# A change to a kernel

A Trainium2 kernel in raw Bass for eight cores. Each change is traced through the code before it is run; then its result is given, and at the end why.

## The inputs

From the reference program:

~~~python
D_MODEL = 1024
BATCH = 8
SEQ = 2048
DEPTH = 4
N_MIXERS = 3
N_A_LAYERS = (DEPTH + 2) // 3
N_B_LAYERS = (DEPTH + 1) // 3
N_C_LAYERS = DEPTH // 3
A_CHUNK = 128
A_GROUPS = 8
A_WIDTH = 3 * D_MODEL
A_GROUP_DIM = A_WIDTH // A_GROUPS
B_WIDTH = D_MODEL
B_WINDOWS = (2, 4, 8, 16)
B_GROUPS = len(B_WINDOWS)
B_GROUP_DIM = B_WIDTH // B_GROUPS
C_WIDTH = D_MODEL
C_KERNEL = 31
MLP_HIDDEN = 4 * D_MODEL
EPS = 1e-6
kernel_name = "interleaved_gmlp_pool_conformer_trunk"
def setup_inputs(seed: int = 0) -> dict:
    key = jax.random.key(seed)
    ks = iter(jax.random.split(key, 32))
    def nrm(shape, scale):
        return jax.random.normal(next(ks), shape, jnp.float32) * scale
    def gain(shape, noise=0.05):
        return 1.0 + nrm(shape, noise)
    na, nb, nc = N_A_LAYERS, N_B_LAYERS, N_C_LAYERS
    return {
        "x": nrm((BATCH, SEQ, D_MODEL), 1.0),
        "norm_mix": gain((DEPTH, D_MODEL)),
        "norm_mlp": gain((DEPTH, D_MODEL)),
        "norm_final": gain((D_MODEL,)),
        "a_w_in": nrm((na, D_MODEL, 2 * A_WIDTH), D_MODEL ** -0.5),
        "a_b_in": nrm((na, 2 * A_WIDTH), 0.01),
        "a_vn_g": gain((na, A_WIDTH)),
        "a_vn_b": nrm((na, A_WIDTH), 0.01),
        "a_w_s": nrm((na, A_GROUPS, A_CHUNK, A_CHUNK), A_CHUNK ** -0.5),
        "a_b_s": gain((na, A_GROUPS, A_CHUNK), 0.1),
        "a_w_out": nrm((na, A_WIDTH, D_MODEL), A_WIDTH ** -0.5),
        "b_w_in": nrm((nb, D_MODEL, B_WIDTH), D_MODEL ** -0.5),
        "b_w_grp": nrm((nb, B_GROUPS, B_GROUP_DIM, B_GROUP_DIM), B_GROUP_DIM ** -0.5),
        "b_b_grp": nrm((nb, B_GROUPS, B_GROUP_DIM), 0.01),
        "b_scale": gain((nb, B_WIDTH), 0.1),
        "b_w_out": nrm((nb, B_WIDTH, D_MODEL), B_WIDTH ** -0.5),
        "c_w_in": nrm((nc, D_MODEL, 2 * C_WIDTH), D_MODEL ** -0.5),
        "c_w_dw": nrm((nc, C_KERNEL, C_WIDTH), C_KERNEL ** -0.5),
        "c_b_dw": nrm((nc, C_WIDTH), 0.01),
        "c_ln_g": gain((nc, C_WIDTH)),
        "c_ln_b": nrm((nc, C_WIDTH), 0.01),
        "c_w_out": nrm((nc, C_WIDTH, D_MODEL), C_WIDTH ** -0.5),
        "m_w1": nrm((DEPTH, D_MODEL, MLP_HIDDEN), D_MODEL ** -0.5),
        "m_w2": nrm((DEPTH, MLP_HIDDEN, D_MODEL), MLP_HIDDEN ** -0.5),
    }
~~~

## The kernel

This version passes the check below. Parts that the changes do not touch are left out, as marked.

~~~python
import numpy as np
from contextlib import ExitStack
import concourse.bass as bass
import concourse.mybir as mybir
from concourse.bass_utils import run_bass_kernel_spmd
F32 = mybir.dt.float32
F32R = mybir.dt.float32r
BF16 = mybir.dt.bfloat16
AF = mybir.ActivationFunctionType
ALU = mybir.AluOpType
DSIZE = {F32: 4, F32R: 4, BF16: 2}
D = 1024
KC = 8
AW = 3072
ACJ = 24
HID = 4096
EPS = 1e-6
# ... lines 18 to 46 left out
def build_pvec(inp):
    pv = np.zeros((128, NPCOL), dtype=np.float32)
    def put(name, v):
        c = _cols(v)
        pv[:, PCOLS[name]:PCOLS[name] + c.shape[1]] = c
# ... lines 52 to 60 left out
    put("b_scale", inp["b_scale"][0])
    pv[:, PCOLS["c_mask"]:PCOLS["c_mask"] + 8] = np.arange(128)[:, None] % 8 == np.arange(8)[None, :]
# ... lines 63 to 68 stand in the diff
        self.lo, self.hi = lo, hi
        self.w = set()
        self.r = set()
        self.subs = []
        self.dead = False
        if lo is not None:
            keep = []
            for o in Res.live:
                if o.lo < hi and lo < o.hi:
                    self.r |= o.used()
                    o.kill()
                    if o.lo < lo:
                        keep.append(Res._rest(o, o.lo, lo))
                    if o.hi > hi:
                        keep.append(Res._rest(o, hi, o.hi))
                else:
                    keep.append(o)
            keep.append(self)
            Res.live = keep
    def used(self):
        u = self.w | self.r
        for x in self.subs:
            u |= x.used()
        return u
    def kill(self):
        self.dead = True
        for x in self.subs:
            x.kill()
    @staticmethod
    def _rest(o, lo, hi):
        n = Res()
        n.lo, n.hi, n.r, n.dead = lo, hi, o.used(), True
        return n
    def split(self, n):
        l = []
        for _ in range(n):
            x = Res()
            x.w, x.r = set(self.w), set(self.r)
            l.append(x)
        self.subs += l
        return l
class Lazy:
    def __init__(self, bank, f):
        self.bank, self.f = bank, f
    def get(self):
        return self.f(self.bank.phys)
class Bank(Res):
    def __init__(self):
        super().__init__()
        self.refs = []
        self.phys = None
    def v(self, f=lambda t: t[:]):
        return Lazy(self, f)
def _r(a):
    return a.get() if isinstance(a, Lazy) else a
def I(_method, *args, **kwargs):
# ... lines 125 to 130 stand in the diff
class Sched:
    ENGS = ("pe", "act", "dve", "pool", "sp")
# ... lines 133 to 143 left out
    def op(self, eng, fns, rd=(), wr=(), cost=0.1, dma=None, nbytes=0, table=None, after=(), tag="", port=False):
# ... lines 145 to 147 left out
        o.i, o.eng, o.fns, o.cost, o.dma, o.nbytes, o.table, o.tag = len(self.ops), eng, fns, cost, dma, nbytes, table, tag
        o.port = port or (eng == "pool" and dma is None)
# ... lines 150 to 186 left out
        order = {e: [] for e in self.ENGS}
# ... lines 188 to 277 left out
        self.order = order
        self.total = max(o.end for o in ops)
    def emit(self, block, banks):
# ... lines 281 to 331 left out
        def play(eng):
            def body(e):
# ... lines 334 to 337 left out
                for lst, o in plan[eng]:
# ... lines 339 to 345 left out
                    o.fns[-1](e).then_inc(sems[o.pos], 1 if o.dma is None else 16)
# ... lines 347 to 359 left out
def c_pe(n, cols=512):
    return n * (cols * 0.4167 + 1.5) * 1e-3 if cols >= 256 else n * 0.06
# ... lines 362 to 375 stand in the diff
    NT = S // 512
    nc = bass.Bass("TRN2", target_bir_lowering=False)
    es = ExitStack()
    Res.live = []
    sc = Sched(nc, es)
    kinds = sorted(set(l % 3 for l in layers))
    dram = {}
    def din(name, shape):
        dram[name] = nc.dram_tensor(name, list(shape), F32, kind="ExternalInput").ap()
# ... lines 385 to 396 left out
    if 2 in kinds:
# ... lines 398 to 400 left out
        din("c_b_dw", (D,))
        din("c_w_out", (1, 2, 128, 4096))
# ... lines 403 to 409 stand in the diff
    used = {}
    def place(name, shape, dt, off, nres):
        used[name] = used.get(name, 0) + 1
# ... lines 413 to 416 left out
    def pers(name, shape, dt, nres=1):
        t, rs, size = place(name, shape, dt, cur[0], nres)
        cur[0] += (size + 31) // 32 * 32
        return t, rs
    X_OFF = cur[0]
    xT, x_r = pers("xT", (128, KC, S), F32, KC * NT)
    x_part = {}
    def xr(kc, tt, cs=slice(0, 512)):
        return x_part[(kc, tt, cs.start)] if cs.stop - cs.start < 512 else x_r[kc * NT + tt]
# ... lines 426 to 430 left out
    pv, (pv_res,) = pers("pv", (128, NPCOL), F32)
    onesr, (onesr_res,) = pers("onesr", (128, 128), F32R)
# ... lines 433 to 440 stand in the diff
        sqb.append((t, nc.alloc_sbuf_tensor_at(f"sqr{i}", [128, 512], F32R, offset=r.lo), r))
    sacc, (sacc_r,) = pers("sacc", (128, 512), F32)
    acc1, (acc1_r,) = pers("acc", (128, 512), F32R)
    rsb = [pers(f"rs{i}", (128, 512), F32) for i in range(2)]
    Z0 = cur[0]
    def zone(name, shape, dt, off, nres=1):
        return place(name, shape, dt, Z0 + off, nres)[:2]
    def xzone(name, shape, dt, off, nres=1):
# ... lines 449 to 452 left out
    last_load = [None]
    w_ops = []
    def take_slot():
        i = ring_n[0] % NSLOT
        ring_n[0] += 1
        return ring[i]
    def load_w(name, idx, blk, view, after=(), parts=1):
        a, b = view
        t, r, key = take_slot()
        n = a * b // parts
        rs = r.split(parts) if parts > 1 else [r]
        for i in range(parts):
            last_load[0] = sc.op("pool", I("dma_start", out=t[:, i * n:(i + 1) * n], in_=dram[name][idx, blk, :, i * n:(i + 1) * n],
                                           max_dma_last_dim=8192), wr=[rs[i]], cost=0.95,
                                 dma=key if i == 0 else sc.dma_key(f"{name}_{idx}_{blk}_{i}"), nbytes=512 * n, after=after[i] if parts > 1 and after else after, tag="load")
            w_ops.append(last_load[0])
        return t[:, 0:a * b].rearrange("p (a b) -> p a b", a=a), rs if parts > 1 else r
    def sp_dma(name, out, in_, rd=(), wr=(), nbytes=0, after=()):
        return sc.op("sp", I("dma_start", out=out, in_=in_), rd=rd, wr=wr, cost=0.06, dma=sc.dma_key(name),
                     nbytes=nbytes, after=after, tag=name)
    sp_dma("params", pv[:], dram["pvec"], wr=[pv_res], nbytes=128 * NPCOL * 4)
    first_x = []
    def load_x(tt, qs=range(4), after=()):
# ... lines 476 to 481 left out
        for tt in range(1, NT):
            load_x(tt)
    sc.op("dve", I("memset", onesf[:], 1.0), wr=[onesf_res])
    sc.op("dve", I("tensor_scalar", out=onesr[:], in0=onesf[:], scalar1=1.0 / D, scalar2=None, op0=ALU.mult),
          rd=[onesf_res], wr=[onesr_res])
# ... lines 487 to 509 stand in the diff
              rd=rd + [eps_res], wr=wr, cost=c_act(n), table="lnexp", tag="ln")
        sc.op("act", I("activation", out=out, in_=out, func=AF.Exp, scale=-0.5), wr=wr, cost=c_act(n), table="lnexp", tag="exp")
# ... lines 512 to 514 left out
    def warm(n, after=()):
        bk = Bank()
        sc.op("pe", [MM(bk.v(lambda t: t[:, 0:128]), sel[:], sel[:], True, True) for _ in range(n)], rd=[sel_res], wr=[bk], cost=c_pe(n, 128),
              after=after, tag="warm")
    def rms(tt, dst=None, mode="pool", cs=slice(0, 512), after=()):
# ... lines 520 to 523 left out
        bk = Bank()
# ... lines 525 to 550 left out
    def scale_x(kc, tt, gcol, out, wr, eng):
        if eng == "act":
            return sc.op("act", I("activation", out=out, in_=xs(kc, tt), func=AF.Copy, scale=pv[:, gcol + kc:gcol + kc + 1]),
                  rd=[xr(kc, tt), pv_res], wr=wr, cost=c_act(), tag="xg")
# ... lines 555 to 659 stand in the diff
            self.gcol = PCOLS[f"norm_mix{l}"]
            self.bucol, self.vgcol, self.vbcol = PCOLS[f"a_bu{ia}"], PCOLS[f"a_vng{ia}"], PCOLS[f"a_vnb{ia}"]
            self.h = [None] * NT
# ... lines 663 to 671 stand in the diff
            wmb, (wmb_r,) = self.wmb = zone("a_wmb", (128, 8, 128), BF16, SM_OFF + 12 * KB)
            ws, (ws_r,) = zone("a_ws", (128, 8, 128), F32, off)
# ... lines 674 to 680 left out
            for half in range(2):
# ... lines 682 to 684 left out
                for cj in range(half * 12, half * 12 + 12):
                    g = cj // 3
                    j = g - half * 4
# ... lines 688 to 700 stand in the diff
                xv_r = [Res(X_OFF + vp * 4 * S + 4096 + c * 1024, X_OFF + vp * 4 * S + 5120 + c * 1024) for c in range(4) for vp in range(6)]
            def vr(tt, c, vp):
# ... lines 703 to 866 left out
            for tt in range(NT):
                if not first or tt not in (pair or (0,)):
                    for vp in range(6):
# ... lines 870 to 877 stand in the diff
                USP(tt)
# ... lines 879 to 881 left out
                elif pair and tt == 1:
                    load_x(2, (3,), after=last_sp)
# ... lines 884 to 889 stand in the diff
        def __init__(self, l):
            self.gcol = PCOLS[f"norm_mix{l}"]
            self.h = [None] * NT
            self.rs = {}
# ... lines 894 to 914 stand in the diff
                sc.op("act", I("activation", out=wgs[:, k, :], in_=wg[:, k, :], func=AF.Copy, scale=pv[:, bscol + k:bscol + k + 1]),
                      rd=[wg_r, pv_res], wr=[wgs_r[k]], cost=c_act(256), tag="wgs")
# ... lines 917 to 932 left out
            for hh in range(2):
                w_, wr_ = wo[hh]
                for j in range(4):
                    dc = hh * 4 + j
                    sc.op("pe", [MM(bk.v(lambda t, dc=dc: t[:, 2 * dc:2 * dc + 2]), w_[:, ec, j * 128:(j + 1) * 128], bp[:, ec, :],
# ... lines 938 to 961 stand in the diff
                hT, hr = h[tt]
                for hh in range(2):
                    w_, wr_ = load_w("b_w_in", 0, hh, (8, 512))
# ... lines 965 to 981 left out
            def P(tt):
                for g in range(4):
# ... lines 984 to 986 left out
                    for c in range(2):
                        ini, ri = (0.0, []) if tt == 0 else (carry[:, g, c:c + 1], [ca_r[g]])
                        sc.op("dve", I("tensor_tensor_scan", out=src[:, c, :], data0=t[:, c, 16:W], data1=t[:, c, 16 - wn:W - wn],
                                       initial=ini, op0=ALU.add, op1=ALU.subtract), rd=[tr] + ri, wr=[sr[c]], cost=1.15, port=True,
                              tag="scan")
# ... lines 992 to 998 stand in the diff
                    if tt == 0:
# ... lines 1000 to 1006 left out
            def S2(tt):
                for dc in range(KC):
                    bk = Bank()
                    hh = dc // 4
                    for half in ((0, 1, 2, 3),):
                        order = [(g, kk) for g in half for kk in range(2)]
                        sc.op("pe", [MM(bk.v(), wf[:, 2 * g + kk, dc * 128:(dc + 1) * 128], pl[(tt, g)][0][:, kk, :],
                                        g == 0 and kk == 0, g == 3 and kk == 1) for g, kk in order],
                              rd=[wf_r[2 * (2 * g + kk) + hh] for g, kk in order] + [pl[(tt, g)][1][kk] for g, kk in order],
                              wr=[bk], cost=c_pe(8), tag="S2")
# ... lines 1017 to 1022 stand in the diff
                    if h[tt + 1] is None:
                        self.norm(tt + 1)
# ... lines 1025 to 1030 stand in the diff
    class MixC:
# ... lines 1032 to 1061 stand in the diff
            E += 128 + 1920
            mv, mv_r = zone("c_mv", (128, 16, 2), F32, E, 16)
# ... lines 1064 to 1090 left out
            def proj(Q, c0, nc_, s, w, wr_, yb, yr):
                bk = Bank()
# ... lines 1093 to 1107 stand in the diff
                    inv_sqrt(rr[:], crms_bk.v(lambda t: t[:, 0:32]), [crms_bk], [rr_r], 32)
                if Q == 0 and s < CRMS[-1]:
# ... lines 1110 to 1114 left out
            early = []
# ... lines 1116 to 1172 left out
            def ur(i, q):
                u_r = ub[i][1]
# ... lines 1175 to 1182 stand in the diff
            cms = {}
            built = {}
            def build(i, j):
                Q = stages[i][0]
                built[(i, j)] = taps(*units[i][j], *cms[Q], "dve" if j % 4 == 3 or i > 2 and j % 2 else "pool")
            for i, (Q, c0, nc_) in enumerate(stages):
                if c0 == 0:
                    w, wr_ = load_w("c_w_in", 0, Q, (8, 512))
# ... lines 1191 to 1229 left out
            for q in range(4):
                bn(3, q)
# ... lines 1232 to 1238 stand in the diff
            for kc in range(3, KC):
                for tt in range(NT):
# ... lines 1241 to 1305 left out
            for qg in range(4):
# ... lines 1307 to 1311 left out
                for dc in range(0 if qg else 5, KC):
                    bk = Bank()
                    cwo(qg, dc, bk, 0, KC)
# ... lines 1315 to 1322 stand in the diff
    sc.dma_key("out")
    def store(tt, cs=slice(0, 512)):
        n = cs.stop - cs.start
        rs = None
        if final:
            rs = rms(tt, None, "pe" if n == 128 else "dve" if tt == NT - 2 else "pool", cs)
        parts = n < 512
# ... lines 1330 to 1334 left out
        def end():
            k = KC // 2 if n == 128 else 2
            for k0 in range(0, KC, k):
                rr = [xr(kc, tt, cs) for kc in range(k0, k0 + k)]
                x_ = xT[:, k0:k0 + k, tt * 512 + cs.start:tt * 512 + cs.stop]
                if final and parts:
                    sc.op("dve", I("tensor_tensor", out=x_, in0=x_, in1=rs[0].unsqueeze(1).broadcast_to([128, k, n]), op=ALU.mult),
                          rd=[rs[1]], wr=rr, cost=c_dve(k * n), port=True, tag="fin")
                elif final:
                    for kc in range(k0, k0 + k):
                        sc.op("dve", I("scalar_tensor_tensor", out=xs(kc, tt), in0=xs(kc, tt), scalar=pv[:, gain_f + kc:gain_f + kc + 1],
                                       in1=rs[0], op0=ALU.mult, op1=ALU.mult), rd=[rs[1], pv_res], wr=[xr(kc, tt)],
                              cost=c_dve(n), port=True, tag="fin")
                sc.op("sp", I("dma_start", out=out_d[tt, :, k0:k0 + k, cs], in_=x_), rd=rr, cost=0.06, dma="out", nbytes=128 * 4 * k * n,
                      tag="out")
        return end
    mixers = []
# ... lines 1352 to 1361 stand in the diff
    sc.schedule()
# ... lines 1363 to 1369 left out
def tiles(w, rows, cols):
    L, K, N = w.shape
    w = w.reshape(L, K // (128 * rows), rows, 128, N // cols, cols).transpose(0, 4, 1, 3, 2, 5)
    return w.reshape(L, -1, 128, rows * cols)
def in_maps_for(inp, x_shards, layers, final):
    f = lambda k: np.asarray(inp[k], dtype=np.float32)
    kinds = set(l % 3 for l in layers)
    shared = {"pvec": build_pvec(inp)}
# ... lines 1378 to 1387 left out
    if 2 in kinds:
# ... lines 1389 to 1392 left out
        for s in range(16):
            for j in range(3):
                for q in range(16):
                    lag = 16 * j + q - s
                    if 0 <= lag < CK:
                        taps[s, :, :, j, q] = wdw[CK - 1 - lag].reshape(128, 8).T
        shared["c_taps"] = taps.reshape(1, 128, 4, 32 * 48).transpose(0, 2, 1, 3)
# ... lines 1400 to 1407 stand in the diff
        m = dict(shared)
# ... lines 1409 to 1420 left out
~~~

## The check

Each version is built for the chip and then run in the instruction-level simulator with its race detector on. The run must end, and the outputs must be finite and agree with the reference within bounds. A version can fail by a data race, a semaphore race, a deadlock, NaN or inf, wrong values, a read of memory that it has not written, or a refusal by the build. The simulator fills memory that was never written with NaN and refuses most reads of bytes that still belong to an earlier tile. The race detector takes semaphore waits and drains, with what follows from them, as order. Queue order serves between TensorE's matmuls and transposes, except in the row-tile case below; on another engine it does not order a compute instruction's write after an earlier compute instruction's read, whatever the distance. It also counts as data races, when nothing orders them, two engines on one PSUM bank and 32-partition quadrant, reads included; two matmuls from different row tiles of one tiling mode into one bank and quadrant; and two Pool instructions in which different Q7 cores both read or both write the same 16 partitions, the cores being counted from each operand's start partition. A wait on an engine's compute instruction covers its earlier compute instructions. Most reads of SBUF or PSUM bytes last written under another tensor's name are refused, padding included.

## Change 1, to the kernel above

~~~diff
--- before.py
+++ after.py
@@ -63,6 +63,7 @@
     put("c_lng", inp["c_ln_g"][0])
     put("c_lnb", inp["c_ln_b"][0])
     return pv
+KORDER = (0, 4, 1, 5, 2, 6, 3, 7)
 class Res:
     live = []
     def __init__(self, lo=None, hi=None):
@@ -125,6 +126,8 @@
     return lambda e: getattr(e, _method)(*[_r(a) for a in args], **{k: _r(v) for k, v in kwargs.items()})
 def MM(out, lhsT, rhs, start, stop):
     return I("matmul", out, lhsT=lhsT, rhs=rhs, start=start, stop=stop)
+def MORE(out, lhsT, rhs, start, stop):
+    return I("matmul", out, lhsT=lhsT, rhs=rhs, start=start, stop=stop, skip_group_check=True)
 class Op:
     __slots__ = ("i", "eng", "fns", "deps", "cost", "dma", "nbytes", "banks", "table", "users", "left",
                  "ready", "start", "end", "pos", "val", "know", "tag", "port")
@@ -362,14 +365,14 @@
 def c_act(n=512):
     return 0.19 + n / 1250.0
 def c_dve(n=512, mode=1):
-    return 0.09 + n / (960.0 * mode)
+    return 0.155 + n / (960.0 * mode)
 def c_pool(n=512):
     return 0.2 + n / 400.0
 NSLOT = 5
 SLOT_ELEMS = 4096
 NSQ = 3
 KB = 1024
-HT_OFF = 54 * KB
+HT_OFF = 0
 SM_OFF = 70 * KB
 def build_program(S, layers, final):
     assert S % 512 == 0
@@ -403,7 +406,7 @@
         x_spill = nc.dram_tensor("x_spill", [NT, 128, 5, 512], F32, kind="Internal").ap()
     if layers:
         din("m_w1", (4, 8, 128, 4096))
-        din("m_w2", (4, 8, 128, 4096))
+        din("m_w2", (4, 16, 128, 2048))
     out_d = nc.dram_tensor("out", [NT, 128, KC, 512], F32, kind="ExternalOutput").ap()
     top = nc.sbuf_usable_end
     cur = [(nc.sbuf_base + 31) // 32 * 32]
@@ -433,8 +436,9 @@
     onesf, (onesf_res,) = pers("onesf", (128, 128), F32)
     ones1, (ones1_res,) = pers("ones1", (128, 128), F32R)
     sel, (sel_res,) = pers("sel", (128, 128), BF16)
-    epst, (eps_res,) = pers("epst", (128, 1), F32)
-    mhalf, (mh_res,) = pers("mhalf", (128, 4), F32)
+    small, (eps_res,) = pers("small", (128, 24), F32)
+    epst, mhalf, invc = small[:, 0:1], small[:, 4:8], small[:, 8:24]
+    mh_res, invc_r = Res(), Res()
     sqb = []
     for i in range(NSQ):
         t, (r,) = pers(f"sq{i}", (128, 512), F32)
@@ -487,23 +491,24 @@
     sc.op("dve", I("tensor_copy", out=ones1[:], in_=onesf[:]), rd=[onesf_res], wr=[ones1_res])
     sc.op("dve", I("memset", sel[:], 0.0), wr=[sel_res])
     sc.op("dve", I("memset", sel[0:1, :], 1.0), wr=[sel_res])
-    sc.op("dve", I("memset", epst[:], EPS), wr=[eps_res])
-    sc.op("pool", I("memset", mhalf[:], -0.5), wr=[mh_res])
+    sc.op("dve", I("memset", epst, EPS), wr=[eps_res])
+    sc.op("pool", I("memset", mhalf, -0.5), wr=[mh_res])
     rbn = [0]
     sqn = [0]
     def next_sq():
         sqn[0] += 1
         return sqb[sqn[0] % NSQ]
-    def sum_squares(tt, acc, acc_r, eng="pool", after=(), cs=slice(0, 512)):
+    def sum_squares(tt, acc, acc_r, eng="pool", after=(), cs=slice(0, 512), order=range(KC), run=None):
         n = cs.stop - cs.start
-        for kc in range(KC):
-            sq, sq_r = (sacc, sacc_r) if kc == 0 else next_sq()[::2]
+        run, run_r = run or (sacc, sacc_r)
+        for k, kc in enumerate(order):
+            sq, sq_r = (run, run_r) if k == 0 else next_sq()[::2]
             sc.op("act", I("activation", out=sq[:, cs], in_=xs(kc, tt)[:, cs], func=AF.Square),
                   rd=[xr(kc, tt, cs)], wr=[sq_r], cost=c_act(n), after=after, tag="sq")
-            if kc:
-                last = kc == KC - 1
-                sc.op(eng, I("tensor_tensor", out=acc[:, cs] if last else sacc[:, cs], in0=sacc[:, cs], in1=sq[:, cs], op=ALU.add),
-                      rd=[sq_r, sacc_r] if last else [sq_r], wr=[acc_r if last else sacc_r],
+            if k:
+                last = k == KC - 1
+                sc.op(eng, I("tensor_tensor", out=acc[:, cs] if last else run[:, cs], in0=run[:, cs], in1=sq[:, cs], op=ALU.add),
+                      rd=[sq_r, run_r] if last else [sq_r], wr=[acc_r if last else run_r],
                       cost=c_pool(n) if eng == "pool" else c_dve(n), port=True, tag="sqadd")
     def inv_sqrt(out, in_, rd, wr, n):
         sc.op("act", I("activation", out=out, in_=in_, func=AF.Ln, bias=epst[:, 0:1], scale=1.0),
@@ -555,105 +560,201 @@
         else:
             sc.op("dve", I("tensor_scalar", out=out, in0=xs(kc, tt), scalar1=pv[:, gcol + kc:gcol + kc + 1],
                            scalar2=None, op0=ALU.mult), rd=[xr(kc, tt), pv_res], wr=wr, cost=c_dve(512, 1.4), port=True, tag="xg")
-    def rmsnorm(tt, gcol, hT, hr, mode="pool", rs=None, after=()):
+    def rmsnorm_steps(tt, gcol, hT, hr, mode="pool", rs=None, after=(), order=range(KC)):
         rs, rs_r = rs or rms(tt, None, mode, after=after)
-        for kc in range(KC):
+        yield
+        for k, kc in enumerate(order):
             sc.op("dve", I("scalar_tensor_tensor", out=hT[:, kc, :], in0=xs(kc, tt),
                            scalar=pv[:, gcol + kc:gcol + kc + 1], in1=rs, op0=ALU.mult, op1=ALU.mult),
                   rd=[xr(kc, tt), rs_r, pv_res], wr=[hr[kc]], cost=c_dve(), port=True, tag="hT")
+            if k % 2:
+                yield
+    def run_all(steps):
+        for _ in steps or ():
+            pass
+    def rmsnorm(*args, **kwargs):
+        run_all(rmsnorm_steps(*args, **kwargs))
     def add_to_x(dc, tt, bk, cs=slice(0, 512)):
         sc.op("dve", I("tensor_tensor", out=xs(dc, tt)[:, cs], in0=bk.v(lambda t, cs=cs: t[:, cs]), in1=xs(dc, tt)[:, cs], op=ALU.add),
               rd=[bk], wr=[xr(dc, tt, cs)], cost=c_dve(cs.stop - cs.start), tag="xadd")
     def mix_h(i):
         return zone(f"hT{i}", (128, KC, 512), BF16, HT_OFF + 8 * KB * (i % 2), KC)
-    PLACES = {0: ((0, 8, 16, 30), (24, 26, 28, 38), (70, 74, 40), (78, 80, 82)),
-              1: ((54, 0, 8, 32), (50, 40, 42, 44), (46, 66), (52, 62, 64)),
-              2: ((0, 8, 16, 24), (46, 48, 50, 52), (32, 36, 62), (40, 42, 44))}
-    def mlp(l, after_tile, mode, last, setup):
+    H_BLK = 4
+    POOL_OFF = 32 * KB
+    POOL_N = 53
+    def c_fast(n=512):
+        return 0.09 + n / 1900.0
+    def mlp(l, nxt, last):
         gcol = PCOLS[f"norm_mlp{l}"]
-        p_h, p_rs, p_a, p_rl = PLACES[l % 3]
-        hT, aT, rl, rst, w = [], [], [], [], {}
-        def prep(tt):
-            hT.append(zone(f"mh{tt}", (128, KC, 512), BF16, p_h[tt] * KB, KC))
-            h, hr = hT[tt]
-            rst.append(zone(f"mrs{tt}", (128, 512), F32, p_rs[tt] * KB))
-            for kc in range(KC):
-                scale_x(kc, tt, gcol, h[:, kc, :], [hr[kc]], "dve" if kc % 2 else "act")
-            rms(tt, (rst[tt][0][:], rst[tt][1][0]), mode[tt])
-        def load(fb):
-            w[fb] = (load_w("m_w1", l, fb, (8, 512)),
-                     load_w("m_w2", l, fb, (4, 1024)))
-        def W1(fb, tt):
-            if fb == 0:
-                prep(tt)
-            if not aT:
-                rl.append(zone("rl0", (128, 512), F32, p_rl[0] * KB))
-                rl.extend(zone(f"rl{j}", (128, 512), F32, p_rl[j] * KB) for j in (1, 2))
-            if len(aT) <= an[0] < len(p_a):
-                aT.append(zone(f"aT{an[0]}", (128, 4, 512), BF16, p_a[an[0]] * KB, 4))
-            if fb not in w:
-                load(fb)
-            wa, wr_ = w[fb][0]
-            a, ar = act_of[(fb, tt)] = aT[an[0] % (3 if fb >= n_one else 2)]
-            an[0] += 1
-            h, hr = hT[tt]
-            for fc in range(4):
+        raw_first = l % 3 == 2
+        h, rst, A, w1 = {}, {}, {}, {}
+        first = [True]
+        pn = [22]
+        rsx_ = []
+        def tile():
+            off = POOL_OFF + pn[0] % POOL_N * KB
+            pn[0] += 1
+            t, (r,) = zone("m_t", (128, 512), BF16, off)
+            return t, r
+        def prep(tt, mode):
+            if raw_first and tt < 2:
+                h[tt] = mix_h4(tt)
+                hT, hr = h[tt]
+                for kc in range(KC):
+                    scale_x(kc, tt, gcol, hT[:, kc, :], [hr[kc]], "dve" if kc % 2 else "act")
+                rst[tt] = rms(tt, None, mode)
+                yield
+            else:
+                if tt == 2:
+                    rsx_.append(zone("m_rsx", (128, 512), F32, POOL_OFF + POOL_N * KB))
+                rs = rms(tt, (rsx_[0][0][:], rsx_[0][1][0]) if tt >= 2 else None, mode)
+                yield
+                h[tt] = mix_hall(tt) if l % 3 == 1 else mix_h4(tt)
+                yield from rmsnorm_steps(tt, gcol, *h[tt], rs=rs)
+        def G1(p, b, i):
+            if i % 2 == 0:
+                w1[(p, b, i // 2)] = load_w("m_w1", l, b * 2 + i // 2, (32, 128))
+            w, wr_ = w1[(p, b, i // 2)]
+            for n, t in ((0, 1), (1, 1), (0, 0), (1, 0)):
+                tt = 2 * p + t
+                hT, hr = h[tt]
                 bk = Bank()
-                for k0, k1 in ((0, 6), (6, 7), (7, 8)) if l % 3 == 2 and (fb, tt) == (0, 0) else ((0, 8),):
-                    w1_op[0] = sc.op("pe", [MM(bk.v(), wa[:, kc, fc * 128:(fc + 1) * 128], h[:, kc, :], kc == 0, kc == KC - 1)
-                                            for kc in range(k0, k1)], rd=[wr_] + hr[k0:k1], wr=[bk], cost=c_pe(k1 - k0), tag="W1")
-                r, (rr,) = rl[rn[0] % 3]
-                rn[0] += 1
-                sc.op("dve", I("scalar_tensor_tensor", out=r[:], in0=bk.v(), scalar=0.0, in1=rst[tt][0][:],
-                               op0=ALU.max, op1=ALU.mult), rd=[bk, rst[tt][1][0]], wr=[rr], cost=c_dve(), tag="relu")
-                sc.op("act", I("activation", out=a[:, fc, :], in_=r[:], func=AF.Square), rd=[rr], wr=[ar[fc]],
-                      cost=c_act(), tag="sqr")
-        def W2(fbs, tt, parts=((0, 512),)):
-            for p0, p1 in parts:
-                cs = slice(p0, p1)
-                for dc in range(KC):
-                    bk = Bank()
-                    for j, fb in enumerate(fbs):
-                        wb, wr_ = w[fb][1]
-                        a, ar = act_of[(fb, tt)]
-                        sc.op("pe", [MM(bk.v(lambda t, cs=cs: t[:, cs]), wb[:, fc, dc * 128:(dc + 1) * 128], a[:, fc, cs],
-                                        j == 0 and fc == 0, j == len(fbs) - 1 and fc == 3) for fc in range(4)],
-                              rd=[wr_] + ar, wr=[bk], cost=c_pe(4, p1 - p0), tag="W2")
-                    add_to_x(dc, tt, bk, cs)
-                while ends:
-                    ends.pop()()
-                if 7 in fbs:
-                    end = after_tile(tt, cs) if len(parts) > 1 else after_tile(tt)
-                    if end:
-                        ends.append(end)
-        an, rn, act_of, ends, w1_op = [0], [0], {}, [], [None]
-        n_one = 8 if l % 3 == 1 else 6
-        one = [(fb, tt) for fb in range(n_one) for tt in range(NT)]
-        W1(0, 0)
-        for i, (fb, tt) in enumerate(one):
-            if i + 1 < len(one):
-                W1(*one[i + 1])
-            elif n_one < 8:
-                an[0] = 2
-                W1(6, 0)
-            W2((fb,), tt)
-            if setup and (fb, tt) == (2, 0):
-                setup(HT_OFF, [w1_op[0]])
-        if n_one < 8:
-            load(7)
-            for tt in range(NT):
-                W1(7, tt)
-                if tt + 1 < NT:
-                    W1(6, tt + 1)
-                if last and tt == NT - 1:
-                    cuts = ((0, 256), (256, 384), (384, 512))
+                for k0, k1 in ((0, 6), (6, 7), (7, 8)) if raw_first and first[0] else ((0, KC),):
+                    sc.op("pe", [MM(bk.v(), w[:, (i % 2 * 2 + n) * KC + kc, :], hT[:, kc, :], kc == 0, kc == KC - 1)
+                                 for kc in range(k0, k1)], rd=[wr_] + hr[k0:k1], wr=[bk], cost=c_pe(k1 - k0), tag="W1")
+                if tt in rst:
+                    sc.op("dve", I("scalar_tensor_tensor", out=bk.v(), in0=bk.v(), scalar=0.0, in1=rst[tt][0],
+                                   op0=ALU.max, op1=ALU.mult), rd=[rst[tt][1]], wr=[bk], cost=c_dve(), tag="relu")
+                else:
+                    sc.op("act", I("activation", out=bk.v(), in_=bk.v(), func=AF.Relu), wr=[bk], cost=c_act(), tag="relu")
+                a, ar = A[(p, b, i, "A%d%d" % (t + 1, n + 1))] = tile()
+                sc.op("act", I("activation", out=a[:], in_=bk.v(), func=AF.Square), rd=[bk], wr=[ar], cost=c_act(), tag="sqr")
+            first[0] = False
+        def comb(out, o_r, x, x_r, y, y_r, op):
+            sc.op("dve", I("tensor_tensor", out=out, in0=x, in1=y, op=op), rd=[r for r in (x_r, y_r) if r is not o_r], wr=[o_r],
+                  cost=c_fast(), port=True, tag="comb")
+        def sums(p, b, i):
+            def get(k):
+                return A[(p, b, i, k)]
+            def put(k, x, y, op, to=None):
+                t, r = A[(p, b, i, k)] = to or tile()
+                comb(t[:], r, get(x)[0][:], get(x)[1], get(y)[0][:], get(y)[1], op)
+            put("S1", "A21", "A22", ALU.subtract)
+            put("m2", "A11", "S1", ALU.subtract)
+            put("m3", "A21", "A11", ALU.subtract, get("A21"))
+            put("n4", "A12", "m2", ALU.subtract)
+        def load2(b, d, plain=False):
+            t, r, key = take_slot()
+            last_load[0] = sc.op("pool", I("dma_start", out=t[:, 0:2048], in_=dram["m_w2"][l, b * 4 + d], max_dma_last_dim=8192), wr=[r],
+                                 cost=0.95, dma=key, nbytes=512 * 2048, tag="load")
+            w_ops.append(last_load[0])
+            v = {k: t[:, j * 512:(j + 1) * 512] for j, k in enumerate(("W11", "W12", "W21", "W22", "T1", "n2", "T4"))}
+            vr = dict(zip(v, r.split(7)))
+            if not plain:
+                comb(v["T1"], vr["T1"], v["W12"], vr["W12"], v["W11"], vr["W11"], ALU.subtract)
+                comb(v["W12"], vr["W12"], v["W22"], vr["W22"], v["W12"], vr["W12"], ALU.add)
+                comb(v["n2"], vr["n2"], v["W22"], vr["W22"], v["T1"], vr["T1"], ALU.add)
+                comb(v["T4"], vr["T4"], v["W21"], vr["W21"], v["n2"], vr["n2"], ALU.subtract)
+            return {k: v[k].rearrange("p (i c) -> p i c", i=4) for k in v}, vr
+        def G2(p, b, d):
+            w, wr_ = load2(b, d)
+            x11, x12, x21, x22 = ((d, 2 * p), (d + 4, 2 * p), (d, 2 * p + 1), (d + 4, 2 * p + 1))
+            a, f, e, g = Bank(), Bank(), Bank(), Bank()
+            def prod(bk, ak, wk, start, outs):
+                mm = MM if start else MORE
+                ts = [A[(p, b, i, ak)] for i in range(H_BLK)]
+                sc.op("pe", [mm(bk.v(), w[wk][:, i, :], ts[i][0][:], start and i == 0, i == H_BLK - 1) for i in range(H_BLK)],
+                      rd=[wr_[wk]] + [r for _, r in ts], wr=[bk], cost=c_pe(4), tag="W2")
+                for dc, tt in outs:
+                    add_to_x(dc, tt, bk)
+            prod(a, "A11", "W11", True, [x11])
+            prod(f, "A12", "W21", True, [x11])
+            prod(e, "m3", "W12", True, [x22])
+            prod(a, "m2", "n2", False, [x21])
+            prod(g, "n4", "W22", True, [x12])
+            prod(e, "A22", "T4", False, [x21])
+            prod(a, "S1", "T1", False, [x12, x22])
+        def plain_block(p, b):
+            ws = [load2(b, d, True) for d in range(4)]
+            for t in range(2):
+                tt = 2 * p + t
+                parts = ((0, 512),)
+                if t:
+                    parts = ((0, 256), (256, 384), (384, 512))
                     for dc in range(KC):
                         rs = xr(dc, tt).split(3)
-                        x_part.update(((dc, tt, c[0]), r) for c, r in zip(cuts, rs))
-                    W2((6, 7), tt, cuts)
-                    ends.pop()()
-                else:
-                    W2((6, 7), tt)
+                        x_part.update(((dc, tt, c[0]), r) for c, r in zip(parts, rs))
+                for p0, p1 in parts:
+                    cs = slice(p0, p1)
+                    for dc in range(KC):
+                        bk = Bank()
+                        w, wr_ = ws[dc % 4]
+                        for n in range(2):
+                            wk = f"W{n + 1}{dc // 4 + 1}"
+                            ts = [A[(p, b, i, "A%d%d" % (t + 1, n + 1))] for i in range(H_BLK)]
+                            sc.op("pe", [MM(bk.v(lambda v, cs=cs: v[:, cs]), w[wk][:, i, :], ts[i][0][:, cs], n == 0 and i == 0,
+                                            n == 1 and i == H_BLK - 1) for i in range(H_BLK)],
+                                  rd=[wr_[wk]] + [r for _, r in ts], wr=[bk], cost=c_pe(4, p1 - p0), tag="W2")
+                        add_to_x(dc, tt, bk, cs)
+                    while ends:
+                        ends.pop()()
+                    ends.append(nxt(tt, cs) if t else nxt(tt))
+            ends.pop()()
+        ends = []
+        work = []
+        def step(n=1):
+            for _ in range(n):
+                if work and next(work[0], work) is work:
+                    work.pop(0)
+        def gen_store(tt):
+            end = nxt(tt)
+            yield
+            end()
+        early = [prep(tt, "pool") for tt in range(2)]
+        yield early
+        for e in early:
+            run_all(e)
+        pipe = [(p, b) for p in range(2) for b in range(4)]
+        for i in range(H_BLK):
+            G1(0, 0, i)
+            sums(0, 0, i)
+        for j, (p, b) in enumerate(pipe):
+            more = j + 1 < len(pipe)
+            if (p, b) == (0, 0):
+                work.extend(prep(tt, "pool") for tt in (2, 3))
+            if (p, b) == (1, 0):
+                work.extend(gen_store(tt) if last else nxt.after_steps(tt) for tt in (0, 1))
+            if (p, b) == (1, 3) and not last:
+                work.extend(iter(nxt.late_steps(tt)) for tt in (0, 1))
+            while (p, b) == (0, 3) and work:
+                step()
+            for i in range(H_BLK):
+                plain = last and not more
+                if more and i < H_BLK - 1:
+                    G1(*pipe[j + 1], i)
+                if not plain:
+                    G2(p, b, i)
+                elif i == 0:
+                    while work:
+                        step()
+                    plain_block(p, b)
+                if more:
+                    if i == H_BLK - 1:
+                        G1(*pipe[j + 1], i)
+                    if not (last and j + 2 == len(pipe)):
+                        sums(*pipe[j + 1], i)
+                step()
+        while work:
+            step()
+        if not last and nxt:
+            for tt in (2, 3):
+                run_all(nxt.after_steps(tt))
+                run_all(nxt.late_steps(tt))
+    def mix_h4(tt):
+        return zone(f"mh{tt}", (128, KC, 512), BF16, 8 * KB * tt, KC)
+    hall = nc.alloc_sbuf_tensor_at("hall", [128, KC, S], BF16, offset=Z0)
+    def mix_hall(tt):
+        return hall[:, :, tt * 512:(tt + 1) * 512], [Res(Z0 + kc * 2 * S + tt * 1024, Z0 + kc * 2 * S + tt * 1024 + 1024) for kc in range(KC)]
     class MixA:
         def __init__(self, l, ia):
             self.ia = ia
@@ -663,9 +764,12 @@
         def norm(self, tt, after=(), mode="pool"):
             self.h[tt] = mix_h(tt)
             rmsnorm(tt, self.gcol, *self.h[tt], mode=mode, after=after)
-        def after_tile(self, tt):
+        def after_steps(self, tt):
             if tt == 0:
-                self.norm(tt)
+                self.h[tt] = mix_h(tt)
+                yield from rmsnorm_steps(tt, self.gcol, *self.h[tt])
+        def late_steps(self, tt):
+            return ()
         def setup(self, off, after=()):
             ia = self.ia
             Sm, S_r = self.S = zone("a_S", (128, ACJ, 128), F32, SM_OFF, ACJ)
@@ -688,13 +792,13 @@
                     sc.op("dve", I("scalar_tensor_tensor", out=Sm[:, cj, :], in0=bk.v(lambda t, j=j: t[:, j * 128:(j + 1) * 128]),
                                    scalar=pv[:, self.vbcol + cj:self.vbcol + cj + 1], in1=bs[:, g, :], op0=ALU.mult, op1=ALU.add),
                           rd=[bk, bs_r, pv_res], wr=[S_r[cj]], cost=c_dve(128), tag="S")
-        def body(self, first):
+        def body(self, first, early):
             ia, h = self.ia, self.h
-            v, v_r = zone("a_v", (128, 4, AW), BF16, 0, 24)
-            bvb, bv_r = zone("a_bvb", (128, AW), BF16, 24 * KB, 6)
+            v, v_r = zone("a_v", (128, 4, AW), BF16, 22 * KB, 24)
+            bvb, bv_r = zone("a_bvb", (128, AW), BF16, 16 * KB, 6)
             st, st_r = zone("a_st", (128, 2, 4, 6, 6), F32, SM_OFF + 14 * KB, 48)
             sm, sm_r = zone("a_sm", (128, 2, 4, 4), F32, SM_OFF + 14 * KB + 1152, 8)
-            UOFF = 30 * KB
+            UOFF = 46 * KB
             pair = (0, 1) if first and NT >= 4 else ()
             if pair:
                 xb = xT[:].bitcast(BF16)
@@ -870,8 +974,7 @@
                         V(tt, vp, load_v(vp))
                     ST(tt)
                 if tt == 0:
-                    if first:
-                        self.setup(UOFF, after=third[:1])
+                    self.setup(UOFF, after=third[:1])
                     uT, u_r = zone("a_uT", (128, ACJ, 512), BF16, UOFF, ACJ)
                 if pair and tt == 0:
                     ST(1)
@@ -884,6 +987,9 @@
                     mid = lambda after: self.norm(2, after=after, mode="dve")
                 elif tt + 1 < NT:
                     self.norm(tt + 1, after=[late_u[0]])
+                else:
+                    for e in early:
+                        run_all(e)
                 WO(tt, mid)
     class MixB:
         W = 528
@@ -894,21 +1000,26 @@
         def norm(self, tt):
             self.h[tt] = mix_h(tt)
             rmsnorm(tt, self.gcol, *self.h[tt], rs=self.rs.get(tt))
-        def after_tile(self, tt):
+        def after_steps(self, tt):
             if tt < 2:
-                self.norm(tt)
+                self.h[tt] = mix_h(tt)
+                yield from rmsnorm_steps(tt, self.gcol, *self.h[tt])
             else:
-                t, (r,) = zone(f"b_rs{tt}", (128, 512), F32, (50 + 2 * (tt - 2)) * KB)
+                t, (r,) = zone(f"b_rs{tt}", (128, 512), F32, (66 + 2 * (tt - 2)) * KB)
                 self.rs[tt] = rms(tt, (t[:], r), "pool" if tt == 2 else "dve")
+                yield
+        def late_steps(self, tt):
+            return ()
         def setup(self, off):
             bgcol, bscol = PCOLS["b_bgrp"], PCOLS["b_scale"]
             self.wf = zone("b_wf", (128, KC, 1024), BF16, SM_OFF, KC * 2)
             self.cb = zone("b_cb", (128, KC), F32, SM_OFF + 16 * KB)
             wf, wf_r = self.wf
             cb, (cb_r,) = self.cb
-            wgs, wgs_r = zone("b_wgs", (128, KC, 256), BF16, off, KC)
-            bp, (bp_r,) = zone("b_bp", (128, KC, 2), BF16, off + 4 * KB)
-            bf, (bf_r,) = zone("b_bf", (128, 3, KC), F32, off + 4 * KB + 32)
+            wgs, wgs_r, _ = take_slot()
+            wgs, wgs_r = wgs[:, 0:2048].rearrange("p (k c) -> p k c", k=KC), wgs_r.split(KC)
+            bp, (bp_r,) = zone("b_bp", (128, KC, 2), BF16, off)
+            bf, (bf_r,) = zone("b_bf", (128, 3, KC), F32, off + 32)
             wg, wg_r = load_w("b_w_grpT", 0, 0, (8, 256))
             wo = [load_w("b_w_out", 0, hh, (8, 512)) for hh in range(2)]
             for k in range(KC):
@@ -938,24 +1049,22 @@
                                     ec == 0, ec == KC - 1) for ec in range(KC)], rd=[wr_, bp_r], wr=[bk], cost=c_pe(8, 128), tag="cb")
             sc.op("dve", I("tensor_reduce", out=cb[:], in_=bk.v(lambda t: t[:, 0:16].rearrange("p (a b) -> p a b", b=2)),
                            axis=mybir.AxisListType.X, op=ALU.add), rd=[bk], wr=[cb_r], tag="cb")
-        def body(self, first):
+        def body(self, first, early):
             W = self.W
             h = self.h
             if first:
                 for tt in range(NT):
-                    self.after_tile(tt)
-            self.setup(45 * KB)
-            wf, wf_r = self.wf
-            cb, (cb_r,) = self.cb
+                    run_all(self.after_steps(tt))
             NP = 6
-            pext = [zone(f"b_px{i}", (128, 2, W), F32, 2 * W * 4 * i) for i in range(NP)]
-            o = 2 * W * 4 * NP
+            pext = [zone(f"b_px{i}", (128, 2, W), F32, 16 * KB + 2 * W * 4 * i) for i in range(NP)]
+            o = 16 * KB + 2 * W * 4 * NP
             win = [zone(f"b_w{i}", (128, 2, 512), F32, o + 4 * KB * i, 2) for i in range(3)]
             o += 12 * KB
-            pool_ = [zone(f"b_pl{i}", (128, 2, 512), BF16, o + 2 * KB * i, 2) for i in range(4)]
+            pool_ = [zone(f"b_pl{i}", (128, 2, 512), BF16, o + 2 * KB * i, 2) for i in range(6)]
+            o += 4 * KB
             fix = zone("b_fx", (128, 2, 16), F32, o + 8 * KB)
             carry, ca_r = zone("b_ca", (128, 4, 2), F32, o + 8 * KB + 128, 4)
-            assert o + 8 * KB + 160 <= 45 * KB
+            assert o + 8 * KB + 160 <= 65 * KB + 256
             pw = {}
             pl = {}
             def S1(tt):
@@ -992,7 +1101,7 @@
                     if tt + 1 < NT:
                         sc.op("act", I("activation", out=carry[:, g, :], in_=src[:, :, 511], func=AF.Copy), rd=sr, wr=[ca_r[g]],
                               cost=0.2, tag="carry")
-                    po, po_r = pool_[g]
+                    po, po_r = pool_[(tt * 4 + g) % 6]
                     pl[(tt, g)] = (po, po_r)
                     sc.op("dve", I("scalar_tensor_tensor", out=po[:], in0=src[:], scalar=1.0 / wn, in1=t[:, :, 16:W],
                                    op0=ALU.mult, op1=ALU.subtract), rd=sr + [tr], wr=po_r, cost=c_dve(1024), port=True, tag="pooled")
@@ -1017,6 +1126,9 @@
                     sc.op("dve", I("scalar_tensor_tensor", out=xs(dc, tt), in0=bk.v(), scalar=cb[:, dc:dc + 1], in1=xs(dc, tt),
                                    op0=ALU.add, op1=ALU.add), rd=[bk, cb_r], wr=[xr(dc, tt)], cost=c_dve(), tag="xadd")
             S1(0)
+            self.setup(65 * KB + 256)
+            wf, wf_r = self.wf
+            cb, (cb_r,) = self.cb
             P(0)
             for tt in range(NT):
                 if tt + 1 < NT:
@@ -1025,6 +1137,11 @@
                     S1(tt + 1)
                     if tt + 2 < NT and h[tt + 2] is None:
                         self.norm(tt + 2)
+                if tt in (1, 2):
+                    next(early[tt - 1])
+                elif tt == 3:
+                    for e in early:
+                        run_all(e)
                 S2(tt)
                 if tt + 1 < NT:
                     P(tt + 1)
@@ -1032,30 +1149,33 @@
         def __init__(self, l):
             self.gcol = PCOLS[f"norm_mix{l}"]
             self.started = False
+            self.hr = [[None] * NT for kc in range(KC)]
         def start(self):
             self.started = True
-            hh = [zone(f"c_h{i}", (128, 4, S), BF16, o * KB, 4) for i, o in enumerate((70, 16))]
-            self.h = [hh[kc // 4][0][:, kc % 4, :] for kc in range(KC)]
-            self.hr = [hh[kc // 4][1][kc % 4].split(NT) for kc in range(KC)]
             _, r, _ = take_slot()
             self.acc = nc.alloc_sbuf_tensor_at("c_acc", [128, S], F32R, offset=r.lo)
             self.acc_r = r.split(NT)
-        def after_tile(self, tt):
+        def after_steps(self, tt):
+            h, hr = mix_hall(tt)
+            for j, kc in enumerate(KORDER):
+                self.hr[kc][tt] = hr[kc]
+                scale_x(kc, tt, self.gcol, h[:, kc, :], [hr[kc]], "act")
+                if tt < 2 and j % 2:
+                    yield
+            sp_dma(f"spill{tt}", x_spill[tt], xT[:, 3:8, tt * 512:(tt + 1) * 512], rd=[xr(kc, tt) for kc in range(3, 8)],
+                   nbytes=128 * 5 * 2048)
+            yield
+        def late_steps(self, tt):
             if not self.started:
                 self.start()
-            h = self.h
-            xg = [scale_x(kc, tt, self.gcol, h[kc][:, tt * 512:(tt + 1) * 512], [self.hr[kc][tt]], "act") for kc in range(KC)]
-            if tt < NT - 1:
-                sum_squares(tt, self.acc[:, tt * 512:(tt + 1) * 512], self.acc_r[tt])
-            else:
-                sum_squares(tt, self.acc[:, tt * 512:(tt + 1) * 512], self.acc_r[tt], "dve", after=[xg[5]])
-            sp_dma(f"spill{tt}", x_spill[tt], xT[:, 3:8, tt * 512:(tt + 1) * 512], rd=[xr(kc, tt) for kc in range(3, 8)],
-                   nbytes=128 * 5 * 2048)
-        def body(self, first):
+            sum_squares(tt, self.acc[:, tt * 512:(tt + 1) * 512], self.acc_r[tt], "dve" if tt == NT - 1 else "pool", order=KORDER,
+                        run=(rsb[0][0], rsb[0][1][0]) if tt == NT - 1 else None)
+            yield
+        def body(self, first, early):
             if first:
                 for tt in range(NT):
-                    self.after_tile(tt)
-            h = [t.rearrange("p (n s) -> p s n", s=16) for t in self.h]
+                    run_all(self.after_steps(tt))
+            h = hall[:].rearrange("p k (n s) -> p k s n", s=16)
             E = 48 * KB
             rr, (rr_r,) = zone("c_r", (128, 32), F32, E)
             st, st_r = zone("c_st", (128, 16, 5, 6), F32, E + 128, 16)
@@ -1093,15 +1213,16 @@
                 norms = Q == 0 and s in CRMS
                 cut = ((0, 6), (6, 7), (7, 8)) if Q == 0 and s < 7 and not norms else ((0, 8),)
                 for k0, k1 in cut:
-                    fns = [MM(bk.v(lambda t: t[:, 0:2 * nc_]), h[kc][:, s, :],
-                              w[:, kc, :].rearrange("p (a c) -> p a c", a=2)[:, :, c0:c0 + nc_], kc == 0, kc == KC - 1)
-                           for kc in range(k0, k1)]
-                    rd, wr = [wr_] + [x for kc in range(k0, k1) for x in self.hr[kc]], [bk]
+                    fns = [MM(bk.v(lambda t: t[:, 0:2 * nc_]), h[:, kc, s, :],
+                              w[:, kc, :].rearrange("p (a c) -> p a c", a=2)[:, :, c0:c0 + nc_], kc == KORDER[0], kc == KORDER[-1])
+                           for kc in KORDER[k0:k1]]
+                    rd, wr = [wr_] + [x for kc in KORDER[k0:k1] for x in self.hr[kc]], [bk]
                     if norms:
                         n = CRMS.index(s) * 8
                         fns = [f for ab in zip(crms_fns[n:n + 8], fns) for f in ab]
                         rd, wr = rd + self.acc_r + [onesr_res], [bk, crms_bk]
-                    last_pe[0] = sc.op("pe", fns, rd=rd, wr=wr, cost=c_pe(k1 - k0, 2 * nc_) + 0.8 * norms, tag="cproj")
+                    last_pe[0] = sc.op("pe", fns, rd=rd, wr=wr, cost=c_pe(k1 - k0, 2 * nc_) + 0.8 * norms, after=crms if Q or s > 6 else (),
+                                       tag="cproj")
                     if norms:
                         crms.append(last_pe[0])
                 if norms and s == CRMS[-1]:
@@ -1175,8 +1296,8 @@
                 return u_r[q >= 4::2] if i == len(stages) - 1 else u_r
             def bn(i, q):
                 sc.op("dve", I("bn_stats", out=st[:, q, i, :], in_=ub[i][0][:, q, :]), rd=ur(i, q), wr=[st_r[q]], cost=c_dve(stages[i][2]), tag="cbn")
-            y[0] = zone("c_y0", (128, 32, 16, 8), BF16, 0, 4)
-            U_OFF = (0, 32, 54, 16)
+            y[0] = zone("c_y0", (128, 32, 16, 8), BF16, 70 * KB, 4)
+            U_OFF = (32, 54, 70, 0)
             stages = [(0, 0, 256), (1, 0, 256), (2, 0, 256), (3, 0, 192), (3, 192, 64)]
             units = [[(k, b) for k in range(c0 // 64, (c0 + nc_) // 64) for b in range(2)] for Q, c0, nc_ in stages]
             yt = yt_r = None
@@ -1232,7 +1353,7 @@
             warm(16, [last_pe[0]])
             u, (u_r,) = zone("c_u3b", (128, 16, 64), F32, U_OFF[3] * KB, 1)
             ub.append((u, u_r.split(4)))
-            zb = [zone(f"c_z{i}", (128, 4, 1024), BF16, (70 + 8 * i) * KB, 16) for i in range(2)]
+            zb = [zone(f"c_z{i}", (128, 4, 1024), BF16, (16 + 8 * i) * KB, 16) for i in range(2)]
             for j in range(2):
                 conv(4, *units[4][j], built[(4, j)], yt, yt_r)
             warm(48, [last_pe[0]])
@@ -1315,8 +1436,6 @@
                     cadd(qg, dc, bk)
             for b in norm_bufs:
                 b.r |= lent.used()
-    invc, (invc_r,) = pers("invc", (128, 16), F32)
-    Z0 = cur[0]
     for j in range(16):
         sc.op("pool", I("memset", invc[:, j:j + 1], 1.0 / (j + 1)), wr=[invc_r])
     gain_f = PCOLS["norm_final"]
@@ -1352,10 +1471,10 @@
     for l in layers:
         mixers.append(MixA(l, l // 3) if l % 3 == 0 else MixB(l) if l % 3 == 1 else MixC(l))
     for li, l in enumerate(layers):
-        mixers[li].body(li == 0)
         nxt = mixers[li + 1] if li + 1 < len(layers) else None
-        modes = {0: ("pool",) * 4, 1: ("dve", "dve", "dve", "pool"), 2: ("dve", "pool", "pool", "pool")}
-        mlp(l, nxt.after_tile if nxt else store, modes[l % 3], nxt is None, nxt.setup if isinstance(nxt, MixA) else None)
+        chan = mlp(l, nxt or store, nxt is None)
+        mixers[li].body(li == 0, next(chan))
+        run_all(chan)
     if not layers:
         for tt in range(NT):
             store(tt)()
@@ -1400,8 +1519,10 @@
         shared["c_b_dw"] = f("c_b_dw")[0]
         shared["c_w_out"] = tiles(f("c_w_out"), 8, 512)
     if layers:
-        shared["m_w1"] = tiles(f("m_w1"), 8, 512)
-        shared["m_w2"] = tiles(f("m_w2"), 4, 1024)
+        w1 = f("m_w1").reshape(-1, KC, 128, 4, 2, 2, 2, 128).transpose(0, 3, 5, 2, 6, 4, 1, 7)
+        shared["m_w1"] = w1.reshape(-1, 8, 128, 4096)
+        w2 = f("m_w2").reshape(-1, 4, 2, 4, 128, 2, 4, 128).transpose(0, 1, 6, 4, 2, 5, 3, 7)
+        shared["m_w2"] = w2.reshape(-1, 16, 128, 2048)
     shared = {k: np.ascontiguousarray(v) for k, v in shared.items()}
     maps = []
     for x in x_shards:
~~~

### Trace

1. The diff in order.
   - `KORDER`, `MORE` (matmul with `skip_group_check`) and `c_dve` cost. `HT_OFF` becomes 0.
   - `m_w2` becomes (4,16,128,2048). `epst`, `mhalf` and `invc` become views of `small` (128,24).
   - `sum_squares` gains `order` and `run`. `rmsnorm` becomes a generator.
   - `mlp` is rewritten: pool of 53 `m_t` tiles at 32 KB, `m_rsx` at 85 KB, seven-product W2, `plain_block` at the end, and `hall` at `Z0`.
   - MixA moves v, bvb, u. MixB moves its buffers, has six pooled tiles, and `wgs` sits in a ring slot. MixC reads `hall`, moves y0/U/z, and takes the `c_acc` slot in `late_steps`.
   - The driver takes `next(chan)`. Host weight layouts change.

2. Is the seven-product algebra right? S1=A21−A22, m2=A11−S1, m3=A21−A11, n4=A12−m2; T1=W12−W11, W12'=W22+W12, n2=W22+T1, T4=W21−n2.
   - x11 receives A11·W11 + A12·W21.
   - x21 receives bank a after m2·n2, then bank e after A22·T4. Every A11 term and every W12/W22 term cancels, leaving A21·W11+A22·W21.
   - x12 receives g=n4·W22 and the final a. The final a is A11W22+A11W12−A21W22+A22W22, so the sum is A11W12+A12W22.
   - x22 receives the first e plus the final a: A21W12+A22W22. All four are correct.

3. Are banks a and e read at the right stages? `prod(e, "m3", "W12", True, [x22])` emits its x add before `prod(e, "A22", "T4", False, ...)`. The later matmul has `wr=[bk]`, so it follows the reader of the bank. The bits stay set, because VectorE accesses do not change them (the Trainium skill's PSUM page), so start=False adds. Each `Bank` is whole, so no other group's start clears it.

4. Does the in-place work keep its sources? `T1` reads W12 before `W12` is overwritten. `m3` overwrites A21 after S1 is formed; nothing reads A21 later in `G2`. Seven 512-column parts make 3584 of 4096 columns. `plain_block` uses no sums and skips the combinations, so it sees raw A21 and W12.

5. Do the host layouts match?
   - w1 after transpose is L, b, i//2, p, i%2, n, kc, c: block `b*2+i//2`, inner index (i%2·2+n)·8+kc, as `G1` indexes.
   - w2 is L, b, d, p, n, half, i, c: block `b*4+d`, part n·2+half = W11, W12, W21, W22. Output dc = half·4+d, as x11/x12 use. The hidden order b·1024+n·512+i·128 agrees in both.

6. Are pool tiles overwritten while needed? Each i takes four A tiles plus S1, m2, n4, so 7, and a block takes 28. Before `G2(cur,3)` the next block has allocated i=0..2: 28+21=49 ≤ 53. `G1(next,3)` comes after `G2(cur,3)`; the order differs at i=3. First trip: pn 22 to 49, offsets 54–82 KB. Middle trips wrap to 32 KB. In the last layer the last block adds only 16. No live tile is hit.

7. Ring slots. A w1 load at slot s is used at i=0,1; the loads between are s+1 and s+2. The w1 for i=2 takes s+3, then s+4 and s, and `G1(...,3)` still reads s+3. `plain_block` takes four slots of five. MixB's setup takes wgs, wg, wo0, wo1: four slots, with wgs held through them.

8. Is `c_acc` overwritten? C's `after_steps` takes six `next` calls per tile, 12 for two, and (1,0) to (1,2) give 12 steps. So `late_steps(0)` starts after `G2(1,3,0)` and takes slot s. `G2` of d=1,2,3 take s+1..s+3 and `c_w_in` Q=0 takes s+4. The Q=1 load takes s, and the printed loop issues it at the next stage, after Q=0's CRMS matmuls that read `acc_r`. Its write waits for them. Lines 1064–1090 and 1191–1229 are left out, so an extra slot there cannot be excluded.

9. Zone reuse.
   - MixA: h 0–16, bvb 16–22, v 22–46, u 46–70 KB, S from 70. Early prep at the last tile comes after `USP(3)` and writes 0–16 KB, whose h readers are already emitted.
   - MixB: pext 16384..41728, win to 54016, pooled to 66304, fix and carry to 66464, below 66816. bp/bf end at 66944, below b_rs at 67584. `hall` rows for tiles 0 and 1 overlap pext, but early prep completes at tt=3 after P(3) was emitted. Reads of `hall` touch only bytes that `hall` wrote.
   - MixB pooled tiles (six): before S2(tt), P(tt) has filled four; P(tt+1) follows S2(tt) in program order.

10. MixC moves. u0 32–48 stays below E=48 KB, u1 54–70, u2 70–86. y0 at 70–78 overlaps u2, where it formerly overlapped u0, an earlier stage, so its life ends sooner than required. u3 at 0 and z at 16 KB replace h regions at the same points where u3 formerly replaced h's second half. Ranges are tracked by `Res` offsets.

11. Is `hall` at the right base? `Z0` is no longer moved by a later `invc`, so `Z0` is the same for `hall` and `zone`. The views of `small` use disjoint columns 0, 4–7 and 8–23, each written before reading under one name. `mh_res` and `invc_r` are separate tracking objects.

12. Space. The new end is `m_rsx` at 87 KB = 89088 bytes. Printed persistent parts: xT 65536, sq 6144, sacc and acc 4096, rs 4096, ones 1536, sel 256, small 96. A ring of 5×8192=40960 and pv near 1 KiB bring about 123.7 KB decimal, giving roughly 212.8 thousand against about 208 KiB. NPCOL and the base are left out, so the exact sum cannot be formed; it is very tight but nothing printed exceeds the limit.

13. Generators. `next(early[0])` at tt=1 emits rms(0) after S2(0), and `early[1]` takes the other `rsb`. `(0,3)` drains work before `G1(1,0)` needs h[2], h[3]. Exhausted generators passed to `run_all` again do nothing. `iter(())` pops normally. All x adds of tiles 0 and 1 precede their stores or `after_steps`, which begin in (1,0).

14. Weighing. No certain fault was found. Rounding of the bf16 sums grows error moderately. The riskiest new access is the `c_acc` slot, closed by the Q=1 load coming after the CRMS reads; the SBUF end is next. The forecast is a pass.

Verdict before the run: it passes the check (chance of passing: 75 in 100).

### Result

The version read memory that it had not written, or went out of bounds.

~~~text
RuntimeError: Attempt to read data for sbuf tensor ring4_48 (id: 11) accessed memory that's potentially conflicting with
  - c_acc_565 (line 1156, 
~~~

## Trying a fix

The message says that a read of `ring4` met bytes last written as `c_acc`. `start` takes its slot without loading it. Counted back five slots, the previous holder is `load2` of `G2(1, 2, 1)`, whose combinations and W2 matmuls are recorded only in the seven parts that `r.split(7)` made. `split` copies `self.w` and `self.r`, never the older `subs`, so `self.acc_r` knows the load but not those accesses. The sums of squares of tile 0 need none of them, and the scheduler may put their write first. The change set this off by splitting the W2 slots. `wgs_r.split(KC)` has the same gap behind `G2(1, 3, 1)`, and so has `load_w` with `parts`. New parts must inherit all earlier uses; mending `split` serves all three.

~~~diff
--- before.py
+++ after.py
@@ -105,5 +105,5 @@
         for _ in range(n):
             x = Res()
-            x.w, x.r = set(self.w), set(self.r)
+            x.w, x.r = set(self.w), self.used()
             l.append(x)
         self.subs += l
~~~

Each write through `acc_r` or the `wgs` parts now waits for the combinations and matmuls of the slot's former holder. The added dependencies all point to operations emitted earlier, so they close no cycle, and no byte of space is added. `Res.__init__` and `_rest` already put `used()` into `r`. The risk left is a second fault that the first hid, for example in the left-out part of MixC, where a slot taken before the CRMS reads would reuse `c_acc`. Chance of passing: 72 in 100.

The patched version failed with a data race.

~~~text
RaceCondition: Single-core race (core 0)
WRITE(ring4_48) without proper synchronization with prior op READ(c_acc_565) which is PE instruction #7273, but this WRITE is only synchronized with PE instructions through #7232. The current op is SDMA packets on SWDGE queue 0 (qPoolDynamic) engines 0,1,2,3,4,5,6,7,8,9,10,11,12,13,14,15 (#190 on engine 0).
Prior Instruction I-22486 :  PE Matmult out=[dt.float32@bank4_set:[[512, 128], [1, 2]]] in=[dt.float32r@onesr_50_set:[[128, 128], [1, 2]], dt.float32r@c_acc_565_set:[[2048, 128], [16, 128]]] start_tensor_calc=True stop_tensor_calc=True tile_size=(128, 128) tile_position=(0, 0) 
[cut]
~~~

### A second try, on top of the first

The first fault is gone: `c_acc` no longer overtakes the reads of its slot's former holder. Now a fault hidden behind it shows, at the other end of the slot's life. The DMA that writes `ring4` waits for PE only through #7232, while a CRMS matmul, #7273, still reads `c_acc`. `late_steps(0)` first runs after `G2(1, 3, 0)`, so d = 1, 2, 3 and `c_w_in` Q = 0 take the other four slots, and the next load reuses this one. Likely a left-out load, of `c_taps`, comes before the CRMS operations are emitted, so their reads are not yet recorded. Before the change no MLP load followed `start`. The slot must again be taken after the last `load2`. Deferring `late_steps` for tiles 0 and 1 restores that distance without new space.

~~~diff
--- before.py
+++ after.py
@@ -725,6 +725,4 @@
             if (p, b) == (1, 0):
                 work.extend(gen_store(tt) if last else nxt.after_steps(tt) for tt in (0, 1))
-            if (p, b) == (1, 3) and not last:
-                work.extend(iter(nxt.late_steps(tt)) for tt in (0, 1))
             while (p, b) == (0, 3) and work:
                 step()
@@ -748,4 +746,6 @@
             step()
         if not last and nxt:
+            for tt in (0, 1):
+                run_all(nxt.late_steps(tt))
             for tt in (2, 3):
                 run_all(nxt.after_steps(tt))
~~~

Four loads of MixC now fit between `c_acc` and the reuse of its slot, as in the version that passed, so the CRMS reads should be recorded before the fifth. Tiles 0 and 1 of x are final by then, and MixA and MixB return empty late steps. No space is added. The remaining risk is a further fault in MixC's moved zones, whose left-out lines cannot be checked. Chance of passing: 72 in 100.

The patched version passed the check.

The run bears out both repairs together. No run tested the deferred `late_steps` with the old `split`, and the patched version was not run on a chip. That the reusing load is one of `c_taps` remains a guess at left-out lines. The patch cures both faults, and gives up emitting the sums of squares of tiles 0 and 1 between the products of block (1,3). For the first fault, `start` could also have merged `r.used()` into `r.r` before its split.

## Why change 1 failed

Two rules decide the case. A write must be ordered after every earlier reader of its bytes, and `split`, or its caller before the split, must therefore hand on the accesses recorded in `subs` (code). A slot must also stay reserved until its last reader is emitted, because the next load can wait only for accesses already recorded (code; the second run shows the missing wait).

Before the change, MLP loads used `load_w` with `parts=1`, so their readers were recorded on the slot's own resource. `start` also came after the last MLP load.

On a chip the first fault would be harmful: nothing printed orders the overwrite after the weight reads. So would the second, where the load could replace the sums before the norm matmuls read them.

The trace in hindsight. Step 8 asked "Is `c_acc` overwritten?" and followed only the later loads. It assumed that the first write to `c_acc` waited for the slot's earlier readers, which the printed `split` does not ensure after `r.split(7)`.

Its forward count failed as well. It found the slot only one MixC load away from reuse, and took that next load to be Q=1's. It did name the doubt: an extra slot in the left-out lines could not be excluded. The second run shows that a load reusing the slot did not wait for the norm matmuls, and taking the slot after the last MLP load ended the race.

Step 7 counted MixB's slots but missed the same loss at `wgs_r.split(KC)`, behind `G2(1,3,1)`. The repaired `split` closes it. Step 14 took the slot as closed in spite of the doubt in step 8.

To carry over. When a change splits a reused buffer's tracking resource into parts, check that the next user inherits the parts' readers, especially if it splits the buffer again before its first write. Check reuse backwards to the previous readers as well as forwards to the next overwrite. In a ring, count every take between a buffer's allocation and the emission of its last reader; a margin of one slot beside left-out code is an open risk.
